# A change to a kernel

A Trainium2 kernel in Tile for eight cores. Each change is traced through the code before it is run; then its result is given, and at the end why.

## The inputs

From the reference program:

~~~python
D_MODEL = 1024
BATCH = 1
SEQ = 1024
DEPTH = 2
N_A = DEPTH // 2
N_B = DEPTH - N_A
HEAD_DIM = 64
N_HEADS = D_MODEL // HEAD_DIM
N_META = 16
BLOCK = 128
PAD = BLOCK - N_META
D_DECAY_LORA = max(32, int(round(1.8 * D_MODEL ** 0.5 / 32)) * 32)
D_AAA_LORA = max(32, int(round(1.8 * D_MODEL ** 0.5 / 32)) * 32)
D_MV_LORA = max(32, int(round(1.3 * D_MODEL ** 0.5 / 32)) * 32)
D_GATE_LORA = max(32, int(round(0.6 * D_MODEL ** 0.8 / 32)) * 32)
D_FF = int(math.ceil(8 * D_MODEL / 3 / 256)) * 256
CONV_WIDTH = 3
GN_EPS = 64e-5
RMS_EPS = 1e-6
kernel_name = "yoco_rwkv7_stickbreaking_hybrid"
~~~

The reference program's inputs, by name, type and shape, before any split over the cores:

~~~text
x: bfloat16 [1, 1024, 1024]
meta_tokens: bfloat16 [16, 1024]
norm_mix_g: bfloat16 [2, 1024]
norm_ffn_g: bfloat16 [2, 1024]
ffn_up: bfloat16 [2, 1024, 5632]
ffn_conv_w: bfloat16 [2, 3, 5632]
ffn_conv_b: bfloat16 [2, 5632]
ffn_down: bfloat16 [2, 2816, 1024]
rw_mix: bfloat16 [1, 6, 1024]
rw_wr: bfloat16 [1, 1024, 1024]
rw_wk: bfloat16 [1, 1024, 1024]
rw_wv: bfloat16 [1, 1024, 1024]
rw_wo: bfloat16 [1, 1024, 1024]
rw_w0: bfloat16 [1, 1024]
rw_w1: bfloat16 [1, 1024, 64]
rw_w2: bfloat16 [1, 64, 1024]
rw_a0: bfloat16 [1, 1024]
rw_a1: bfloat16 [1, 1024, 64]
rw_a2: bfloat16 [1, 64, 1024]
rw_g1: bfloat16 [1, 1024, 160]
rw_g2: bfloat16 [1, 160, 1024]
rw_kk: bfloat16 [1, 1024]
rw_ka: bfloat16 [1, 1024]
rw_rk: bfloat16 [1, 16, 64]
rw_lnx_g: bfloat16 [1, 1024]
rw_lnx_b: bfloat16 [1, 1024]
rw_v0: bfloat16 [0, 1024]
rw_v1: bfloat16 [0, 1024, 32]
rw_v2: bfloat16 [0, 32, 1024]
kv_norm_g: bfloat16 [1024]
sb_wk: bfloat16 [1024, 1024]
sb_wv: bfloat16 [1024, 1024]
sb_wq: bfloat16 [1, 1024, 1024]
sb_wo: bfloat16 [1, 1024, 1024]
final_norm_g: bfloat16 [1024]
~~~

## The kernel

This version passes the check below. Parts that the changes do not touch are left out, as marked.

~~~python
from contextlib import ExitStack
import numpy as np
import concourse.bass as bass
from concourse import mybir
from concourse.kernels.custom_comms.mesh import tile_mesh_alltoall_device
from concourse.libnrt import PhysicalAddress, get_dma_mask_from_physical, logical_to_physical_core_id
AF = mybir.ActivationFunctionType
OP = mybir.AluOpType
BF = mybir.dt.bfloat16
HF = mybir.dt.float16
F32 = mybir.dt.float32
G8 = [list(range(8))]
L, D, NM, T, NC_ = 1040, 1024, 16, 130, 8
E0 = T + 4
E1 = T + 2
FF, F2 = 2816, 5632
C = 64
NCH = 17
LP = NCH * C
NPAIR = 9
LN2 = float(np.log(2.0))
GN_EPS, RMS_EPS = 64e-5, 1e-6
def input_shard_spec():
    ax = ("core_a", "core_b", "hbm")
    return {
        "rw_kk": (None, ax),
        "rw_ka": (None, ax),
        "rw_rk": (None, ax, None),
        "rw_lnx_g": (None, ax),
        "rw_lnx_b": (None, ax),
    }
def _consts():
# ... lines 33 to 39 left out
    i64 = ((p % 64) == np.arange(64)[None, :]).astype(np.float32)
    nst = -(p > c).astype(np.float32)
    nstc = -(p <= c).astype(np.float32)
    am = (p < c).astype(np.float32)
    parts = dict(ident=ident, mask=np.concatenate([lt, le, lt, le, gt], 1), bones=bones, i64=i64, nst=nst, nstc=nstc, nbg=-30000.0 * (1.0 - am), neg=-np.ones((128, 128), np.float32))
    offs, cols, o = {}, [], 0
    for k, v in parts.items():
        offs[k] = (o, v.shape[1])
        cols.append(v)
        o += v.shape[1]
    return np.ascontiguousarray(np.concatenate(cols, 1).astype(np.float16)), offs
def kernel(tc, ins, outs):
    nc = tc.nc
    V, A, P, PE = nc.vector, nc.scalar, nc.gpsimd, nc.tensor
# ... lines 54 to 56 left out
    def evac(out, in_):
        flip[0] ^= 1
        if flip[0]:
            A.copy(out, in_)
        else:
            V.tensor_copy(out, in_)
# ... lines 63 to 66 left out
    with cpool as cp, wpool as wp:
        def slab_rows(w2d, k0, n=4, gate=None, gate_fn=None):
            t = wp.tile([128, 4, 1024], BF, name="slab", tag="slab")
            if gate is not None:
                (gate_fn or P.tensor_copy)(t[0:1, 0, 0:1], gate)
            nc.sync.dma_start(out=t[:, 0:n, :], in_=w2d[k0 * 128:(k0 + n) * 128, :].rearrange("(k p) n -> p k n", p=128))
            return t
        def slab_cols(w2d, c0, gate=None):
            t = wp.tile([128, 8, 512], BF, name="slabc", tag="slab")
            if gate is not None:
                P.tensor_copy(t[0:1, 0, 0:1], gate)
            nc.sync.dma_start(out=t[:], in_=w2d[:, c0:c0 + 512].rearrange("(k p) n -> p k n", p=128))
            return t
        def two(w2d, gate=None, gate_fn=None):
            return [slab_rows(w2d, 0, gate=gate, gate_fn=gate_fn), slab_rows(w2d, 4)]
        def ksl(slabs, kt, m):
            return slabs[kt // 4][:, kt % 4, m * 128:(m + 1) * 128]
        cst = cp.tile([128, cnp.shape[1]], HF, name="cst")
        A.dma_start(out=cst[:, 0:128], in_=cdram[:, 0:128])
        A.preload_act_table_set("natural_log_exp_and_others")
        def cc(name):
            o, n = coff[name]
            return cst[:, o:o + n]
        ident = cc("ident")
        identb = cp.tile([128, 128], BF, name="identb")
        V.tensor_copy(identb[:], ident)
        ones = cp.tile([128, 128], BF, name="ones")
        V.memset(ones[:], 1.0)
        mb = cp.tile([128, E0], BF, name="mb")
        V.memset(mb[:], 1.0)
        V.memset(mb[:, 0:2], 0.0)
        epsr = cp.tile([128, 1], F32, name="epsr")
        V.memset(epsr[:], RMS_EPS)
        epsg = cp.tile([128, 1], F32, name="epsg")
        V.memset(epsg[:], GN_EPS)
        bkk = cp.tile([128, 1], F32, name="bkk")
        V.memset(bkk[:], 10.0 * LN2)
        H = cp.tile([128, 8, E0], F32, name="H")
        VT = cp.tile([128, 112], F32, name="VT")
        CV = [cp.tile([128, 4, 44], F32, name=f"CV{i}") for i in range(2)]
        YG = cp.tile([128, 4 + LP], HF, name="YG")
# ... lines 108 to 111 left out
        for nme in "kvrg":
            rcv[nme] = rp.tile([128, LP], HF, name=f"r_{nme}")
            P.memset(rcv[nme][:, L:LP], 0.0)
        rwa = rp.tile([128, 2, LP], HF, name="r_wa")
# ... lines 116 to 118 left out
        AR = p1.tile([128, 2, LP], BF, name="AR")
        ARc = AR[:].rearrange("p a (c s) -> p a c s", s=C)
        PP = p1.tile([128, NCH, C + 1], F32, name="PP")
        aF = p1.tile([128, NCH, C], HF, name="aF")
        bt = p1.tile([128, NCH, C], BF, name="bt")
        kt = p1.tile([128, NCH, C], BF, name="kt")
        bh = p1.tile([128, NCH, C], HF, name="bh")
        kh = p1.tile([128, NCH, C], HF, name="kh")
        bvb = p1.tile([128, LP], HF, name="bvb")
        SS = p1.tile([128, NCH + 1, C], HF, name="SS")
# ... lines 129 to 133 left out
        ET = mybir.EngineType
        with tc.sbuf_pool(name="p0", bufs=1) as sp, tc.psum_pool(name="q0", bufs=8) as pp, tc.manual_schedule(engines={ET.PE, ET.Activation, ET.DVE, ET.SP}):
            def bank(dt=F32):
                return pp.tile([128, 512 if dt is F32 else 1024], dt, name="bk", tag="bk")
            xa = sp.tile([128, 1024], BF, name="xa")
            xm = sp.tile([22, 1024], BF, name="xm")
            offx = nc.s_assert_within(pid * T - 20 * s1, 0, 890, skip_runtime_bounds_check_because="core 0 starts at 0, core 7 at 890")
            xin = ins["x"][0]
            vA = sp.tile([64, 128], BF, name="vA")
            vB = p1.tile([32, 128], BF, name="vB")
            vC = sp.tile([5, 128], BF, name="vC")
# ... lines 145 to 149 left out
            w1t = sp.tile([128, 8, 64], BF, name="w1t")
            a1t = sp.tile([128, 8, 64], BF, name="a1t")
            g1t = sp.tile([128, 8, 160], BF, name="g1t")
            w2t = sp.tile([65, 1024], BF, name="w2t")
            a2t = sp.tile([65, 1024], BF, name="a2t")
# ... lines 155 to 160 left out
            def vec(t, nm, r0, n):
                nc.sync.dma_start(out=t[r0:r0 + n, :], in_=ins[nm][:].flatten().rearrange("(r p) -> r p", p=128))
# ... lines 163 to 175 left out
            vt = sp.tile([128, 64], F32, name="vt")
            vtb = sp.tile([128, 64], BF, name="vtb")
# ... lines 178 to 180 left out
            sq = sp.tile([128, 1024], BF, name="sq")
            ss = sp.tile([128, 2], F32, name="ss")
            V.memset(ss[:], 1.0)
            A.activation(sq[:], xa[:], AF.Square, accum_out=ss[:, 0:1])
            nm_ = sp.tile([22, 1024], HF, name="nm_")
            V.scalar_tensor_tensor(nm_[:], xm[:], 1.0, xm[:], OP.mult, OP.mult, accum_out=ss[0:22, 1:2])
            rs = sp.tile([128, 2], F32, name="rs")
            A.activation(rs[:], ss[:], AF.Ln, scale=1.0 / D, bias=epsr[:])
            A.activation(rs[:], rs[:], AF.Exp, scale=-0.5)
            na = sp.tile([128, 1024], HF, name="na")
            V.tensor_scalar(na[:], xa[:], rs[:, 0:1], None, OP.mult)
            V.tensor_scalar(nm_[:], xm[:], rs[0:22, 1:2], None, OP.mult)
            def vb(i, n, k=8):
                return vtb[:, i:i + k].unsqueeze(2).to_broadcast([128, k, n])
            xpn = sp.tile([128, 8, 154], HF, name="xpn")
            V.memset(xpn[:, :, 0:4], 0.0)
# ... lines 197 to 212 left out
            xpr = sp.tile([128, 8, 154], BF, name="xpr")
# ... lines 214 to 225 left out
            ng = sp.tile([128, 8, T], HF, name="ng")
            dx = sp.tile([128, 8, T], HF, name="dx")
            V.tensor_copy(ng[:], xpn[:, :, bass.ds(off + 4, T)])
            V.tensor_tensor(dx[:], xpn[:, :, bass.ds(off + 3, T)], ng[:], OP.subtract)
            def mix_tile():
                return sp.tile([128, 8, T], HF, name="mx", tag="mx", bufs=4)
            def mixed_v(i):
                m = mix_tile()
                for k in range(8):
                    V.scalar_tensor_tensor(m[:, k, :], dx[:, k, :], vt[:, 16 + 8 * i + k:17 + 8 * i + k], ng[:, k, :], OP.mult, OP.add)
                return m
            def mixed_a(i):
                m = mix_tile()
                for k in range(8):
                    A.activation(m[:, k, :], dx[:, k, :], AF.Copy, scale=vt[:, 16 + 8 * i + k:17 + 8 * i + k])
                V.tensor_tensor(m[:], m[:], ng[:], OP.add)
                return m
            def mixed_p(i):
                m = mix_tile()
                P.tensor_tensor(m[:], dx[:], vb(16 + 8 * i, T), OP.mult)
                P.tensor_tensor(m[:], m[:], ng[:], OP.add)
                return m
            sndt = [wp.tile([128, 4096], HF, name="slabh", tag="slab") for _ in range(2)]
            snd = {}
# ... lines 250 to 253 left out
            def a2a(nme):
                tile_mesh_alltoall_device(tc, by8(rcv[nme]), snd[nme], replica_groups=G8)
# ... lines 256 to 264 left out
            tw = sp.tile([65, T], HF, name="tw")
            ta = sp.tile([65, T], HF, name="ta")
# ... lines 267 to 271 left out
            for ia, (nme, w2, tt, sc) in enumerate((("w", w2t, tw, -0.5 * float(np.exp(-0.5))), ("a", a2t, ta, -0.5))):
                tmp = sp.tile([128, 8, T], F32, name="tmp", bufs=2)
                for g in range(3):
                    m0, n = 3 * g, min(3, 8 - 3 * g)
                    b = bank()
                    for j in range(n):
                        PE.matmul(b[:, j * T:(j + 1) * T], w2[:, (m0 + j) * 128:(m0 + j + 1) * 128], tt[:], start=True, stop=True)
                    A.activation(tmp[:, m0:m0 + n, :], b[:, 0:n * T].rearrange("p (m t) -> p m t", m=n), AF.Tanh, scale=0.5)
                V.tensor_scalar(swa[:, ia], tmp[:], sc, sc, OP.mult, OP.add)
            tile_mesh_alltoall_device(tc, rwa[:, :, 0:L].rearrange("p a (r t) -> p a r t", r=8), swa, "R P a S F -> S P a R F", replica_groups=G8)
            xg = mixed_a(5)
            def proj(dst, slabs, src, g0=0, g1=3):
                for g in range(g0, g1):
                    m0, n = 3 * g, min(3, 8 - 3 * g)
                    b = bank()
                    for j in range(n):
                        for k in range(8):
                            PE.matmul(b[:, j * T:(j + 1) * T], ksl(slabs, k, m0 + j), src[:, k, :], start=(k == 0), stop=(k == 7))
                    A.copy(dst[:, m0:m0 + n, :], b[:, 0:n * T].rearrange("p (m t) -> p m t", m=n))
# ... lines 291 to 303 left out
            gs = wp.tile([128, 4096], BF, name="slabg", tag="slab")
            g2a, g2b = gs[:, 0:1024], gs[0:32, 1024:2048]
            cvr = gs[0:88, 2048:2560].rearrange("p (l a t) -> p l a t", l=2, a=2)
            tg1 = p1.tile([128, T], HF, name="tg1")
            tg2 = p1.tile([32, T], HF, name="tg2")
            A.activation(tg1[:], b[:, 0:T], AF.Tanh, scale=0.5)
            A.activation(tg2[:], b2[0:32, 0:T], AF.Tanh, scale=0.5)
            wv = [slab_rows(ins["rw_wv"][0], 0, gate=tg2[0:1, 0:1], gate_fn=A.copy)]
            V.tensor_scalar(tg1[:], tg1[:], 0.5, 0.5, OP.mult, OP.add)
            V.tensor_scalar(tg2[:], tg2[:], 0.5, 0.5, OP.mult, OP.add)
            A.preload_act_table_set("natural_log_exp_and_others")
            proj(snd["r"], wr, xr, 0, 2)
# ... lines 316 to 328 left out
            cum = wp.tile([128, 2048], F32, name="slabf", tag="slab")[:, 0:LP]
            Pinv = wp.tile([128, 2048], F32, name="slabf", tag="slab")[:, 0:LP].rearrange("p (c s) -> p c s", s=C)
            rn = wp.tile([128, 2048], F32, name="slabf", tag="slab")[:, 0:LP]
            hb = wp.tile([128, 4096], HF, name="slabh", tag="slab")
# ... lines 333 to 335 left out
            cumc = cum.rearrange("p (c s) -> p c s", s=C)
            V.tensor_tensor_scan(cum, fl(kh), rwa[:, 0, :], 0.0, OP.mult, OP.add)
            A.activation(PP[:, :, 1:C + 1], cumc, AF.Exp)
            A.activation(Pinv, cumc, AF.Exp, scale=-1.0)
            k2 = wp.tile([128, 4096], HF, name="slabh", tag="slab")[:, 0:LP].rearrange("p (c s) -> p c s", s=C)
            k2f = k2.rearrange("p c s -> p (c s)")
            kam = sp.tile([128, 2], F32, name="kam")
            V.tensor_scalar(kam[:, 0:1], kav, -1.0, None, OP.mult)
            V.tensor_scalar(kam[:, 1:2], kav, -1.0, 1.0, OP.mult, OP.add)
            t1 = aF
            V.tensor_scalar(by8(fl(t1)), by8(rwa[:, 1, :]), kam[:, 0:1], kam[:, 1:2], OP.mult, OP.add)
            V.memset(k2[:, L // C, L % C:], 0.0)
            V.tensor_tensor(by8(k2f), by8(rcv["k"]), by8(fl(t1)), OP.mult)
            for o, n in pieces:
                b = bank()
                PE.matmul(b[:, 0:n], cc("bones"), fl(ksq)[:, o:o + n], start=True, stop=True)
                V.tensor_scalar(rn[:, o:o + n], b[:, 0:n], 1e-24, float(2.0 ** 20), OP.max, OP.mult)
            for sl in (slice(0, 512), slice(512, LP)):
                A.activation(rn[:, sl], rn[:, sl], AF.Ln)
                A.activation(rn[:, sl], rn[:, sl], AF.Exp, scale=-0.5, bias=bkk[:])
            def keys1(lo, hi):
                V.scalar_tensor_tensor(kknf[:, lo:hi], rcv["k"][:, lo:hi], kkv, rn[:, lo:hi], OP.mult, OP.mult)
                hl = min(hi, L)
                V.tensor_tensor(nbf[:, lo:hl], kknf[:, lo:hl], rwa[:, 1, lo:hl], OP.mult)
            def keys2(lo, hi):
                c0, c1 = lo // C, hi // C
                V.tensor_tensor(aF[:, c0:c1], kkn[:, c0:c1], PP[:, c0:c1, 0:C], OP.mult)
                A.copy(ARc[:, 0, c0:c1], aF[:, c0:c1])
                V.tensor_tensor(bt[:, c0:c1], nb[:, c0:c1], Pinv[:, c0:c1], OP.mult)
                V.tensor_tensor(kt[:, c0:c1], k2[:, c0:c1], Pinv[:, c0:c1], OP.mult)
            def keys3(lo, hi):
                c0, c1 = lo // C, hi // C
                V.tensor_tensor(ARc[:, 1, c0:c1], rv["r"][:, c0:c1], PP[:, c0:c1, 1:C + 1], OP.mult)
            def keys4(lo, hi):
                c0, c1 = lo // C, hi // C
                V.tensor_tensor(bh[:, c0:c1], nb[:, c0:c1], Ph[:, c0:c1], OP.mult)
                V.tensor_tensor(kh[:, c0:c1], k2[:, c0:c1], Ph[:, c0:c1], OP.mult)
# ... lines 373 to 377 left out
            for kh_ in range(2):
                for g in range(3):
                    m0, n = 3 * g, min(3, 8 - 3 * g)
                    for j in range(n):
                        for k in range(4 * kh_, 4 * kh_ + 4):
                            PE.matmul(bvs[g][:, j * T:(j + 1) * T], ksl(wv, k, m0 + j), xv[:, k, :], start=(k == 0 and j == 0), stop=(k == 7), skip_group_check=True)
                    if kh_:
                        A.copy(snd["v"][:, m0:m0 + n, :], bvs[g][:, 0:n * T].rearrange("p (m t) -> p m t", m=n))
            a2a("v")
            brk = p1.tile([128, 128], HF, name="brk")
            mones = p1.tile([128, 128], HF, name="mones")
            cen = p1.tile([128, 128], HF, name="cen")
            gl = p1.tile([128, LP], HF, name="gl")
            bog = p1.tile([128, LP], HF, name="bog")
            V.tensor_scalar(brk[:], cc("bones"), rkv, None, OP.mult)
            V.tensor_scalar(mones[:], cc("bones"), 1.0 / 64, None, OP.mult)
            V.scalar_tensor_tensor(cen[:], cc("bones"), -1.0 / 64, ident, OP.mult, OP.add)
            def gate():
                for g in range(3):
                    m0, n = 3 * g, min(3, 8 - 3 * g)
                    b = b1()
                    for j in range(n):
                        PE.matmul(b[:, j * T:(j + 1) * T], g2a[:, (m0 + j) * 128:(m0 + j + 1) * 128], tg1[:], start=True, stop=False)
                        PE.matmul(b[:, j * T:(j + 1) * T], g2b[:, (m0 + j) * 128:(m0 + j + 1) * 128], tg2[:], start=False, stop=True)
                    A.copy(snd["g"][:, m0:m0 + n, :], b[:, 0:n * T].rearrange("p (m t) -> p m t", m=n))
                    yield
                a2a("g")
                wo0.extend(two(ins["rw_wo"][0], rcv["g"][0:1, 0:1]))
                yield
# ... lines 407 to 429 left out
        with ExitStack():
# ... lines 431 to 433 left out
            with tc.sbuf_pool(name="p1b", bufs=5) as st, tc.psum_pool(name="q1b", bufs=8) as pp:
                def b1(dt=F32):
                    return pp.tile([128, 512 if dt is F32 else 1024], dt, name="b1", tag="b1")
                load = {"A": 0.0, "V": 0.0}
                def ev(out, in_, cols):
                    ca, cv = load["A"] + cols * 0.83 + 60, load["V"] + cols * 1.04 + 65
                    if ca <= cv:
                        load["A"] = ca
                        A.copy(out, in_)
                    else:
                        load["V"] = cv
                        V.tensor_copy(out, in_)
                def mm(out, l, r, start=False):
                    PE.matmul(out, l, r, start=start, stop=True, skip_group_check=True)
                hsl = [slice(64 * h, 64 * h + 64) for h in range(2)]
                def scan_chunk(c, QG):
                    j = c % 2
                    b = b1()
                    for h in range(2):
                        mm(b[hsl[h], 0:64], ident[hsl[h], hsl[h]], QG[hsl[h], j, 2, :], True)
                    for h in range(2):
                        mm(b[hsl[h], 0:64], QG[hsl[h], j, 0, :], SS[hsl[h], c, :])
                    V.scalar_tensor_tensor(SS[:, c + 1, :], SS[:, c, :], PP[:, c, C:C + 1], b[:, 0:64], OP.mult, OP.add)
                    load["V"] += 200
                fin = ((0, 512), (512, 384), (896, 192))
                def bonus(g):
                    o, n = fin[g]
                    bb = b1()
                    PE.matmul(bb[:, 0:n], brk[:], bvb[:, o:o + n], start=True, stop=True)
                    bo = st.tile([128, 512], HF, name="bo", bufs=1)
                    V.tensor_tensor(bo[:, 0:n], bb[:, 0:n], rcv["v"][:, o:o + n], OP.mult)
                    V.scalar_tensor_tensor(bog[:, o:o + n], bo[:, 0:n], lbv, rcv["g"][:, o:o + n], OP.add, OP.mult)
                    load["V"] += 2 * n
                    yield
                def finish(g, y):
                    o, n = fin[g]
                    yc = b1()
                    PE.matmul(yc[:, 0:n], cen[:], y[:, 0:n], start=True, stop=True)
                    y2 = st.tile([128, 512], BF, name="y2", bufs=2)
                    A.activation(y2[:, 0:n], yc[:, 0:n], AF.Square)
                    yg = st.tile([128, 512], HF, name="yg", bufs=2)
                    V.tensor_tensor(yg[:, 0:n], yc[:, 0:n], gl[:, o:o + n], OP.mult)
                    yield
                    va = b1()
                    PE.matmul(va[:, 0:n], mones[:], y2[:, 0:n], start=True, stop=True)
                    rs2 = st.tile([128, 512], F32, name="rs2", bufs=2)
                    A.activation(rs2[:, 0:n], va[:, 0:n], AF.Ln, bias=epsg[:])
                    rs3 = st.tile([128, 512], HF, name="rs3", bufs=2)
                    A.activation(rs3[:, 0:n], rs2[:, 0:n], AF.Exp, scale=-0.5)
                    yield
                    V.tensor_tensor(yg[:, 0:n], yg[:, 0:n], rs3[:, 0:n], OP.mult)
                    V.tensor_tensor(YG[:, 4 + o:4 + o + n], yg[:, 0:n], bog[:, o:o + n], OP.add)
                ys = [None] * 3
                def pair(p):
# ... lines 488 to 491 left out
                    MK = st.tile([128, 2, 5, 64], HF, name="MK", bufs=9)
                    for d in range(2):
                        b = b1()
                        bv = b[:, 0:320].rearrange("p (a t) -> p a t", a=5)
                        for o in (0, 2, 4):
                            for c in range(nch):
# ... lines 498 to 501 left out
                                else:
                                    mm(bv[hsl[c], 4, :], AR[hs, 0, tt], btf[hs, tt])
                        V.tensor_tensor(MK[0:n, d], bv[0:n], cc("mask")[0:n].rearrange("p (a t) -> p a t", a=5), OP.mult)
                    load["V"] += 800
                    yield
                    def np_tile():
                        b = b1()
                        return b[:, 0:384].rearrange("p (h a t) -> p h a t", h=2, a=3), st.tile([128, 2, 3, 64], HF, name="NP", bufs=14)
# ... lines 510 to 516 left out
                    for c in range(nch):
                        mm(bv[hsl[c], :, 2, :], ident[hsl[c], hsl[c]], cc("i64")[hsl[c]].unsqueeze(1).to_broadcast([64, 2, 64]))
                    ev(cur[0:n], bv[0:n], 384)
                    yield
                    for it in range(1, 5):
# ... lines 522 to 533 left out
                        if it == 3:
                            TM = st.tile([128, 2, 4, 64], HF, name="TM", bufs=6)
# ... lines 536 to 545 left out
                    TX = st.tile([128, 2, 2, 64], HF, name="TX", bufs=6)
                    UW = st.tile([128, 2, 128], HF, name="UW", bufs=6)
                    QG = st.tile([128, 2, 4, 64], HF, name="QG", bufs=8)
# ... lines 549 to 565 left out
                    for i in range(6):
                        if nch == 1 and i in (0, 2, 3):
                            continue
                        for d in range(2):
                            for c in range(nch):
                                hs, rs_ = hsl[c ^ d], hsl[c]
                                U, W = UW[rs_, d, 0:64], UW[rs_, d, 64:128]
# ... lines 573 to 584 left out
                def scan():
                    for c in range(NCH - 1):
                        while c // 2 not in qgs:
                            yield
                        scan_chunk(c, qgs[c // 2])
                        scanned[0] = c + 1
                        yield
                def post(p, n, nch, QG):
                    yield
                    g = 0 if p < 4 else 1 if p < 7 else 2
                    if ys[g] is None:
                        ys[g] = st.tile([128, 512], HF, name="ysb", bufs=3)
                    b = b1()
                    o = (p - (0, 4, 7)[g]) * 128
                    for j in range(nch):
# ... lines 600 to 602 left out
                        for h in range(2):
                            mm(b[hsl[h], 64 * j:64 * j + 64], SS[hsl[h], 2 * p + j, :], AR[hsl[h], 1, tt])
                    V.tensor_tensor(ys[g][:, o:o + n].rearrange("p (a t) -> p a t", t=64), b[:, 0:n].rearrange("p (a t) -> p a t", t=64), QG[:, 0:nch, 3, :], OP.add)
                    load["V"] += 200
                    if p in (3, 6, 8):
# ... lines 608 to 637 left out
        def a2a_tokens(sp, bank, src_ap, ne, name):
            wb = bank()
            for _ in range(9):
                PE.matmul(wb[:, 0:3 * ne], ones[:], src_ap[:, 0:3, :], start=True, stop=True)
            r = sp.tile([128, 8, ne], HF, name="rcv" + name)
            tile_mesh_alltoall_device(tc, r[:], src_ap, replica_groups=G8)
            return r
        def windows(buf, start, ne):
            a = buf[:, start:start + ne].unsqueeze(1).to_broadcast([128, 8, ne])
            return bass.AP(a.tensor, a.offset, [a.ap[0], [T, 8], [1, ne]])
        def add_proj(sp, bank, slabs, src, hv, ne):
            for g in range(3):
                m0, n = 3 * g, min(3, 8 - 3 * g)
                b = bank()
                for j in range(n):
                    for k in range(8):
                        PE.matmul(b[:, j * ne:(j + 1) * ne], ksl(slabs, k, m0 + j), src[:, k, :], start=(k == 0), stop=(k == 7))
                V.tensor_tensor(hv[:, m0:m0 + n, :], hv[:, m0:m0 + n, :], b[:, 0:n * ne].rearrange("p (m t) -> p m t", m=n), OP.add)
        def rstd(sp, bank, hv, ne, warm=0, keep=None, inv=None):
            b = bank()
            sq = sp.tile([128, 8, E0], BF, name="sqn")
# ... lines 659 to 663 left out
            for _ in range(warm):
                PE.matmul(wb[:, 0:3 * ne], ones[:], sq[:, 0:3, 0:ne], start=True, stop=True)
            r = keep if keep is not None else sp.tile([128, E0], F32, name="rstd")
            lg = inv if inv is not None else r
            A.activation(lg[:, 0:ne], b[:, 0:ne], AF.Ln, scale=1.0 / D, bias=epsr[:])
            A.activation(r[:, 0:ne], lg[:, 0:ne], AF.Exp, scale=-0.5)
            if inv is not None:
                A.activation(inv[:, 0:ne], lg[:, 0:ne], AF.Exp, scale=0.5)
            return r
        def prescaled(sp, hv, gi, ne, name):
            t = sp.tile([128, 8, ne], F32, name=name)
            for k in range(8):
                V.tensor_scalar(t[:, k, :], hv[:, k, :], VT[:, gi + k:gi + k + 1], None, OP.mult)
            return t
        def normed(out, hg, r, ne):
            for k in (0, 2, 4, 6):
                V.tensor_tensor(out[:, k:k + 2, :], hg[:, k:k + 2, :], r[:, 0:ne].unsqueeze(1).to_broadcast([128, 2, ne]), OP.mult)
        fw = {}
        def ffn_loads(lay, n0=0, n1=17, gate=None):
            up, dn = ins["ffn_up"][lay], ins["ffn_down"][lay]
            cb, dsl = fw.setdefault(lay, ({}, {}))
            for n, i in list(enumerate((0, 5, 6, "d0", 1, 7, "d1", 2, 8, "d2", 3, 9, "d3", 4, 10, "d4", "d5")))[n0:n1]:
                gt = gate if n < 10 else None
                if isinstance(i, int):
                    cb[i] = slab_cols(up, 512 * i, gt)
                else:
                    j = int(i[1])
                    dsl[j] = slab_rows(dn, 4 * j, min(4, 22 - 4 * j), gate=gt)
        def ffn(lay, hv, ne, mask, extra=None, idle=None):
# ... lines 693 to 698 left out
            with tc.sbuf_pool(name="ff", bufs=1) as sp, tc.psum_pool(name="fq", bufs=5) as pp, tc.manual_schedule(engines={mybir.EngineType.Activation, mybir.EngineType.Pool}):
                def bank():
                    return pp.tile([128, 512], F32, name="bk", tag="bk")
                hg = prescaled(sp, hv, 16 + 8 * lay, ne, "hg")
                hb = sp.tile([128, 8, ne], BF, name="hb")
# ... lines 704 to 716 left out
                hn = sp.tile([128, 8, ne], HF, name="hn")
                normed(hn, hg, r, ne)
                act = sp.tile([128, 22, no], HF, name="act")
                acc = [pp.tile([128, 512], F32, name=f"acc{i}", bufs=1) for i in range(3)]
                w = CV[lay]
                def conv(m):
                    if m in pre:
                        b = sp.tile([128, ne], F32, name=f"u{m}")
# ... lines 725 to 729 left out
                    t = sp.tile([128, no], F32, name="cv", bufs=8)
                    A.activation(t[:], b[:, 2:ne], AF.Identity, scale=w[:, 2, m:m + 1], bias=w[:, 3, m:m + 1])
                    V.scalar_tensor_tensor(t[:], b[:, 1:ne - 1], w[:, 1, m:m + 1], t[:], OP.mult, OP.add)
                    V.scalar_tensor_tensor(t[:], b[:, 0:no], w[:, 0, m:m + 1], t[:], OP.mult, OP.add)
                    return t
                def gated(i, tg, tv):
                    sg = sp.tile([128, no], F32, name="sg", bufs=4)
                    A.activation(sg[:], tg[:], AF.Silu)
                    V.tensor_tensor(act[:, i, :], sg[:], tv[:], OP.mult)
                def down(i):
                    for m in range(8):
                        PE.matmul(acc[m // 3][:, (m % 3) * no:(m % 3) * no + no], dsl[i // 4][:, i % 4, m * 128:(m + 1) * 128], act[:, i, :], start=(i == 0 and m % 3 == 0), stop=(i == 21), skip_group_check=True)
                hist = []
                for i in range(22):
# ... lines 744 to 757 left out
                for g in range(3):
                    n = min(3, 8 - 3 * g)
                    V.tensor_tensor(ho[:, 3 * g:3 * g + n, :], ho[:, 3 * g:3 * g + n, :], acc[g][:, 0:n * no].rearrange("p (m t) -> p m t", m=n), OP.add)
            return ho
        with tc.sbuf_pool(name="w0", bufs=1) as sp, tc.psum_pool(name="w0q", bufs=4) as pp:
            bank = lambda: pp.tile([128, 512], F32, name="bk", tag="bk")
            yr = a2a_tokens(sp, bank, windows(YG, 0, E0), E0, "y")
            add_proj(sp, bank, wo0, yr, H, E0)
        _d=nc.dram_tensor('dbg_H1',[128, 8, 134],F32,kind='Internal')
# ... lines 767 to 769 left out
        rkq = rp.tile([128, 2, L], HF, name="r1_kq")
        rcv = {"v": rp.tile([128, L], HF, name="r1_v"), "k": rkq[:, 0, :], "q": rkq[:, 1, :]}
        OG = rp.tile([128, 2 + L], HF, name="OG")
        V.memset(OG[:, 0:2], 0.0)
        rlast = rp.tile([128, E0], F32, name="rlast")
        rinv = rp.tile([128, E0], F32, name="rinv")
        skq = rp.tile([128, 2, 8, T], HF, name="skq")
        s1v = rp.tile([128, 8, T], HF, name="s1v")
# ... lines 778 to 780 left out
        def load_qkv():
            for n, w in (("k", ins["sb_wk"]), ("q", ins["sb_wq"][0]), ("v", ins["sb_wv"])):
                wsb[n] = []
                for i in range(2):
                    t = wp2.tile([128, 4, 1024], BF, name=f"w2_{n}{i}")
                    P.tensor_copy(t[0:1, 0, 0:1], H[0:1, 7, 0:1])
                    nc.sync.dma_start(out=t[:], in_=w[i * 512:(i + 1) * 512, :].rearrange("(k p) n -> p k n", p=128))
                    wsb[n].append(t)
        h2 = ffn(0, H, E0, None, load_qkv)
        wo1 = two(ins["sb_wo"][0])
        _d=nc.dram_tensor('dbg_H2',[128, 8, 132],F32,kind='Internal')
        nc.gpsimd.dma_start(out=_d[:],in_=h2)
        with tc.sbuf_pool(name="qk", bufs=1) as sp, tc.psum_pool(name="qkp", bufs=7) as pp, tc.manual_schedule(engines={mybir.EngineType.Activation}):
            bank = lambda: pp.tile([128, 512], F32, name="bk", tag="bk")
            ho = h2[:, :, 2:E1]
            xkv = sp.tile([128, 8, T], HF, name="xkv")
            xq = sp.tile([128, 8, T], HF, name="xq")
# ... lines 798 to 802 left out
            rr = sp.tile([128, T], F32, name="rr")
            V.tensor_tensor(rr[:], r[:, 0:T], rinv[:, 4:4 + T], OP.mult)
            for nme, src in (("k", xkv), ("q", xq), ("v", xkv)):
# ... lines 806 to 809 left out
                for k, g in todo:
                    m0, n = gs[g]
                    for j in range(n):
                        PE.matmul(bs[g][:, j * T:(j + 1) * T], ksl(wsb[nme], k, m0 + j), src[:, k, :], start=(k == 0 and j == 0), stop=(k == 7), skip_group_check=True)
                for (m0, n), b in zip(gs, bs):
                    bv = b[:, 0:n * T].rearrange("p (m t) -> p m t", m=n)
# ... lines 816 to 823 left out
        hsl = [slice(64 * h, 64 * h + 64) for h in range(2)]
        nkb = 9
        tail0 = 1024
        tn = L - tail0
        lead = {g: (q0 + qn - 1) // 128 for g, (q0, qn) in enumerate(groups)}
        def mm(out, l, r, start=False):
            PE.matmul(out, l, r, start=start, stop=True, skip_group_check=True)
        with tc.sbuf_pool(name="at", bufs=1) as sp, tc.manual_schedule(engines={mybir.EngineType.Activation, mybir.EngineType.PE, mybir.EngineType.DVE, mybir.EngineType.Pool}):
            vtok = sp.tile([128, 9, 128], HF, name="vtok")
            units = {}
            zer = sp.tile([128, 512], HF, name="zer")
            V.memset(zer[:], 0.0)
            with tc.psum_pool(name="atp", bufs=3) as pp:
                ssum = sp.tile([128, 2, nkb - 1, tn], HF, name="ssum")
                tails = {}
                Dv, es, ex = {}, {}, {}
                def prefix(g, kb):
                    q0, qn = groups[g]
                    qs, n, ls, sb_ = units[g, kb]
                    first = kb == lead[g]
                    for h in range(2):
                        mm(Dv[g][:, h, qs - q0:qn], cc("nst"), sb_[:, h, :], first and (h == 0 or g < 2))
                def exponent(g, kb):
                    q0, qn = groups[g]
                    qs, n, ls, sb_ = units[g, kb]
                    es[g, kb] = e = sp.tile([128, 2, 384], F32, name="e", bufs=6)
                    V.tensor_tensor(e[:, :, 0:n], Dv[g][:, :, qs - q0:qn], ls, OP.subtract)
                def advance(g, kb):
                    q0, qn = groups[g]
                    qs, n, ls, sb_ = units[g, kb]
                    if kb > 0:
                        for h in range(2):
                            mm(Dv[g][:, h, qs - q0:qn], cc("nstc"), sb_[:, h, :])
                        prefix(g, kb - 1)
                def weights(g, kb):
                    n = units[g, kb][1]
                    ex[g, kb] = wt = sp.tile([128, 2, 384], HF, name="wt", bufs=4)
                    A.activation(wt[:, :, 0:n], es.pop((g, kb))[:, :, 0:n], AF.Exp)
                def unit(i, parts):
                    z = pp.tile([128, 2, 512], F32, name="z2")
                    off, cols = 0, []
                    for part in parts:
                        if part == "tail":
                            for h in range(2):
                                mm(z[:, h, off + 8 * tn:off + nkb * tn], zer[:, 0:128], zer[:, 0:tn], True)
                            for kb in range(nkb):
                                kn = min(128, L - 128 * kb)
                                for h in range(2):
                                    mm(z[0:kn, h, off + kb * tn:off + (kb + 1) * tn], rcv["k"][hsl[h], 128 * kb:128 * kb + kn], rcv["q"][hsl[h], tail0:L], kb == 0)
                            for h in range(2):
                                mm(z[0:tn, h, off + 8 * tn:off + nkb * tn], ident[0:tn, 0:tn], cc("nbg")[0:tn, 0:tn])
                            n = nkb * tn
                        else:
                            g, kb = part
# ... lines 878 to 880 left out
                            for h in range(2):
                                mm(z[:, h, off:off + n], rcv["k"][hsl[h], 128 * kb:128 * kb + 128], rcv["q"][hsl[h], qs:qs + n], True)
                            if 128 * kb >= q0:
                                for h in range(2):
                                    mm(z[:, h, off:off + 128], ident, cc("nbg"))
                        cols.append((part, off, n))
                        off += n
                    ls = sp.tile([128, 2, off], HF, name=f"ls{i}")
                    sb_ = sp.tile([128, 2, off], HF, name=f"sb{i}")
                    s32 = sp.tile([128, 2, 512], F32, name="s32", bufs=4)
                    A.activation(s32[:, :, 0:off], z[:, :, 0:off], AF.Softplus)
                    V.tensor_tensor(ls[:], s32[:, :, 0:off], z[:, :, 0:off], OP.subtract)
                    P.tensor_copy(sb_[:], s32[:, :, 0:off])
                    for part, o, n in cols:
                        if part == "tail":
                            tails["ls"], tails["sb"] = ls[:, :, o:o + n], sb_[:, :, o:o + n].rearrange("p h (k t) -> p h k t", t=tn)
                        else:
                            g, kb = part
                            units[part] = (max(groups[g][0], 128 * kb), n, ls[:, :, o:o + n], sb_[:, :, o:o + n])
                def vt(b, g):
                    ks = range(8 * g, min(9, 8 * g + 8))
                    for k in ks:
                        n = min(128, L - 128 * k)
                        PE.transpose(b[0:n, (k % 8) * 128:(k % 8) * 128 + 128], rcv["v"][:, 128 * k:128 * k + n], ident)
                    n = 128 if g == 0 else 16
                    A.copy(vtok[0:n, ks[0]:ks[-1] + 1, :], b[0:n, 0:128 * len(ks)].rearrange("p (k c) -> p k c", c=128))
                order = [[(2, 6), (2, 5)], [(1, 3)], [(2, 7), (1, 5), "tail"], [(2, 4), (2, 3)], [(1, 4), (2, 2)], [(1, 2)], [(0, 2), (0, 1)], [(1, 1)], [(2, 1), (2, 0)], [(1, 0)], [(0, 0)]]
                ld = 3
                for i, parts in enumerate(order):
                    unit(i, parts)
                    if i == 0:
                        vb_ = [pp.tile([128, 1024], HF, name=f"vb{g}", bufs=1) for g in range(2)]
                        idle = vb_[1]
                    if i == 3:
                        vt(vb_[0], 0)
                        vt(vb_[1], 1)
                        wm = pp.tile([128, 512], F32, name="vb1", bufs=1)
                        Dv[2] = pp.tile([128, 2, 256], F32, name="vb0", bufs=1)
                    if i == 4:
                        prefix(2, 7)
                    if i in (7, 9):
                        advance(2, 7 if i == 7 else 6)
                    if i in (5, 7, 9):
                        exponent(2, 7 - (i - 5) // 2)
                    if i > 4:
                        for _ in range(1 if i < 10 else 5):
                            mm(wm[:], zer[:, 0:128], zer[:], True)
                    for _ in range(2):
                        if i > 0 and ld < 8:
                            ffn_loads(1, ld, ld + 1, rcv["v"][0:1, 0:1])
                            ld += 1
                sv, lst = tails["sb"], tails["ls"]
                P.memset(ssum[:, :, nkb - 2, :], 0.0)
                P.tensor_copy(ssum[0:tn, :, nkb - 2, :], sv[0:tn, :, nkb - 1, :])
                for kb in range(nkb - 3, -1, -1):
                    P.tensor_tensor(ssum[:, :, kb, :], ssum[:, :, kb + 1, :], sv[:, :, kb + 1, :], OP.add)
                A.preload_act_table_set("natural_log_exp_and_others")
                Dv[1] = pp.tile([128, 2, 512], F32, name="z2")
                Dv[0] = pp.tile([128, 2, 512], F32, name="z2")
                O2 = pp.tile([128, 2, 512], F32, name="z2")
                OO = [pp.tile([128, 512], F32, name="vb1", bufs=1), O2[:, 0, :]]
                DT = O2[:, 1, :]
                begun = set()
                def output(g, kb):
                    q0, qn = groups[g]
                    qs, n, ls, sb_ = units[g, kb]
                    c0 = qs - q0
                    wt = ex.pop((g, kb))
                    if g < 2:
                        for h in range(2):
                            mm(OO[g][hsl[h], c0:qn], vtok[:, kb, hsl[h]], wt[:, h, 0:n], (g, h) not in begun)
                            begun.add((g, h))
                    else:
                        for i in range(c0 // 128, 2):
                            for h in range(2):
                                mm(OO[i][hsl[h], 384:512], vtok[:, kb, hsl[h]], wt[:, h, 128 * i - c0:128 * i - c0 + 128], (i, h) not in begun)
                                begun.add((i, h))
                def tail1():
                    dv = DT[:, 0:2 * nkb * tn].rearrange("p (h k t) -> p h k t", h=2, t=tn)
                    mm(dv[:, :, 0:nkb - 1, :], cc("nst"), sv[:, :, 0:nkb - 1, :], True)
                    mm(dv[:, :, nkb - 1, :], cc("nst")[0:tn, :], sv[0:tn, :, nkb - 1, :])
                    mm(dv[:, :, 0:nkb - 1, :], cc("neg"), ssum[:])
                def tail15():
                    et = sp.tile([128, 2, nkb * tn], F32, name="et")
                    V.tensor_tensor(et[:], DT[:, 0:2 * nkb * tn].rearrange("p (h k) -> p h k", h=2), lst, OP.subtract)
                    wtt = sp.tile([128, 2, nkb, tn], HF, name="wtt")
                    A.activation(wtt[:], et[:].rearrange("p h (k t) -> p h k t", t=tn), AF.Exp)
                    return wtt
                def tail2(wtt):
                    o = DT[:, 320:320 + 2 * tn].rearrange("p (h t) -> p h t", h=2)
                    for kb in range(nkb):
                        kn = min(128, L - 128 * kb)
                        mm(o, vtok[0:kn, kb, :], wtt[0:kn, :, kb, :])
                    for h in range(2):
                        A.copy(OG[hsl[h], 2 + tail0:2 + L], o[hsl[h], h, :])
                early = [(2, 7), (2, 6), (2, 5)]
                seq = [(1, 5), (2, 4), (1, 4), (0, 2), (1, 3), (2, 3), (0, 1), (1, 2), (2, 2), "t", (0, 0), (1, 1), (2, 1), (1, 0), (2, 0)]
                advance(2, 5)
                prefix(1, lead[1])
                for st in early:
                    weights(*st)
                late = list(early)
                for st in seq:
                    if st == (1, 4):
                        prefix(0, lead[0])
                    if st == (1, 2):
                        tail1()
                    if st == "t":
                        wtt = tail15()
                    else:
                        exponent(*st)
                        advance(*st)
                        weights(*st)
                        late.append(st)
                    for _ in range(2 if len(late) > 2 else 1):
                        if len(late) > 1:
                            output(*late.pop(0))
                    if st == (1, 0):
                        tail2(wtt)
                for st in late:
                    output(*st)
                q1, n1 = groups[1]
                V.tensor_copy(OG[:, 2 + q1:2 + q1 + n1], OO[1][:, 0:n1])
                A.copy(OG[:, 2:2 + n1], OO[0][:, 0:n1])
                q2 = groups[2][0]
                for i in range(2):
                    (V.tensor_copy if i else A.copy)(OG[:, 2 + q2 + 128 * i:130 + q2 + 128 * i], OO[i][:, 384:512])
        _d=nc.dram_tensor('dbg_OG',[128, 1040],BF,kind='Internal')
        nc.gpsimd.dma_start(out=_d[:],in_=OG[:,2:2+L])
        with tc.sbuf_pool(name="w1", bufs=1) as sp, tc.psum_pool(name="w1q", bufs=4) as pp:
            bank = lambda: pp.tile([128, 512], F32, name="bk", tag="bk")
            orr = a2a_tokens(sp, bank, windows(OG, 0, E1), E1, "o")
            ffn_loads(1, 8, 17, orr[0:1, 0, 0:1])
            add_proj(sp, bank, wo1, orr, h2, E1)
        rstack.close()
        _d=nc.dram_tensor('dbg_H3',[128, 8, 132],F32,kind='Internal')
        nc.gpsimd.dma_start(out=_d[:],in_=h2)
        mb1 = cp.tile([128, E1], BF, name="mb1")
        V.tensor_copy(mb1[:], mb[:, bass.ds(2 * s1, E1)])
        gpc = tc.sbuf_pool(name="gather", bufs=1)
        gp = gpc.__enter__()
        ga = [gp.tile([65, 8, 2, 256], BF, name=f"ga{i}") for i in range(4)]
        h4 = ffn(1, h2, E1, mb1[:], idle=lambda: [P.memset(t[:], 0.0) for t in ga])
        with tc.sbuf_pool(name="fin", bufs=1) as sp, tc.psum_pool(name="finq", bufs=6) as pp:
            bank = lambda dt=F32: pp.tile([128, 512 if dt is F32 else 1024], dt, name="bk", tag="bk")
            gh = sp.tile([128, 8, T], BF, name="gh")
# ... lines 1027 to 1029 left out
            sq = sp.tile([128, 8, T], BF, name="sqf")
            rb = bank()
            for k0, k1 in ((0, 3), (3, 6), (6, 8)):
                A.activation(sq[:, k0:k1, :], h4[:, k0:k1, :], AF.Square)
                for k in range(k0, k1):
                    for t in range(2):
                        PE.matmul(rb[0:65, t:t + 1], sq[:, k, 65 * t:65 * t + 65], ones[:, 0:1], start=(k == 0 and t == 0), stop=(k == 7), skip_group_check=True)
            for k in range(8):
                for t in range(2):
                    PE.transpose(bt[k // 2][0:65, t * 256 + (k % 2) * 128:t * 256 + (k % 2) * 128 + 128], gh[:, k, 65 * t:65 * t + 65], identb[:])
            rt = sp.tile([65, 2], F32, name="rt")
            A.activation(rt[:], rb[0:65, 0:2], AF.Ln, scale=1.0 / D, bias=epsr[0:65])
            A.activation(rt[:], rt[:], AF.Exp, scale=-0.5)
            om = [sp.tile([65, 2, 256], BF, name=f"om{i}") for i in range(4)]
            for i in range(4):
# ... lines 1045 to 1074 left out
~~~

## The check

Each version is built for the chip and then run in the instruction-level simulator with its race detector on. The run must end, and the outputs must be finite and agree with the reference within bounds. A version can fail by a data race, a semaphore race, a deadlock, NaN or inf, wrong values, a read of memory that it has not written, or a refusal by the build. The simulator fills memory that was never written with NaN and refuses most reads of bytes that still belong to an earlier tile. Tile gives a tile its slot at its first write; tiles of one tag take their slots in the order in which the code first writes them, while other ready work may be reordered; a deadlock over slots is found when the kernel is built.

## Change 1, to the kernel above

~~~diff
--- before.py
+++ after.py
@@ -918,24 +918,34 @@
                         Dv[2] = pp.tile([128, 2, 256], F32, name="vb0", bufs=1)
                     if i == 4:
                         prefix(2, 7)
+                    if i == 7:
+                        sv, lst = tails["sb"], tails["ls"]
+                        P.memset(ssum[:, :, nkb - 2, :], 0.0)
+                        P.tensor_copy(ssum[0:tn, :, nkb - 2, :], sv[0:tn, :, nkb - 1, :])
+                        for kb in range(nkb - 3, -1, -1):
+                            P.tensor_tensor(ssum[:, :, kb, :], ssum[:, :, kb + 1, :], sv[:, :, kb + 1, :], OP.add)
                     if i in (7, 9):
                         advance(2, 7 if i == 7 else 6)
                     if i in (5, 7, 9):
                         exponent(2, 7 - (i - 5) // 2)
-                    if i > 4:
-                        for _ in range(1 if i < 10 else 5):
-                            mm(wm[:], zer[:, 0:128], zer[:], True)
+                    if i == 9:
+                        dv = wm[:, 0:2 * nkb * tn].rearrange("p (h k t) -> p h k t", h=2, t=tn)
+                        mm(dv[:, :, 0:nkb - 1, :], cc("nst"), sv[:, :, 0:nkb - 1, :], True)
+                        mm(dv[:, :, nkb - 1, :], cc("nst")[0:tn, :], sv[0:tn, :, nkb - 1, :])
+                        mm(dv[:, :, 0:nkb - 1, :], cc("neg"), ssum[:])
+                        et = sp.tile([128, 2, nkb * tn], F32, name="et")
+                        V.tensor_tensor(et[:], wm[:, 0:2 * nkb * tn].rearrange("p (h k) -> p h k", h=2), lst, OP.subtract)
+                    elif i == 10:
+                        Dv[1] = pp.tile([128, 2, 512], F32, name="z2")
+                        for _ in range(5):
+                            mm(Dv[1][:, 0, :], zer[:, 0:128], zer[:], True)
+                    elif i > 4:
+                        mm(wm[:], zer[:, 0:128], zer[:], True)
                     for _ in range(2):
                         if i > 0 and ld < 8:
                             ffn_loads(1, ld, ld + 1, rcv["v"][0:1, 0:1])
                             ld += 1
-                sv, lst = tails["sb"], tails["ls"]
-                P.memset(ssum[:, :, nkb - 2, :], 0.0)
-                P.tensor_copy(ssum[0:tn, :, nkb - 2, :], sv[0:tn, :, nkb - 1, :])
-                for kb in range(nkb - 3, -1, -1):
-                    P.tensor_tensor(ssum[:, :, kb, :], ssum[:, :, kb + 1, :], sv[:, :, kb + 1, :], OP.add)
                 A.preload_act_table_set("natural_log_exp_and_others")
-                Dv[1] = pp.tile([128, 2, 512], F32, name="z2")
                 Dv[0] = pp.tile([128, 2, 512], F32, name="z2")
                 O2 = pp.tile([128, 2, 512], F32, name="z2")
                 OO = [pp.tile([128, 512], F32, name="vb1", bufs=1), O2[:, 0, :]]
@@ -955,22 +965,11 @@
                             for h in range(2):
                                 mm(OO[i][hsl[h], 384:512], vtok[:, kb, hsl[h]], wt[:, h, 128 * i - c0:128 * i - c0 + 128], (i, h) not in begun)
                                 begun.add((i, h))
-                def tail1():
-                    dv = DT[:, 0:2 * nkb * tn].rearrange("p (h k t) -> p h k t", h=2, t=tn)
-                    mm(dv[:, :, 0:nkb - 1, :], cc("nst"), sv[:, :, 0:nkb - 1, :], True)
-                    mm(dv[:, :, nkb - 1, :], cc("nst")[0:tn, :], sv[0:tn, :, nkb - 1, :])
-                    mm(dv[:, :, 0:nkb - 1, :], cc("neg"), ssum[:])
-                def tail15():
-                    et = sp.tile([128, 2, nkb * tn], F32, name="et")
-                    V.tensor_tensor(et[:], DT[:, 0:2 * nkb * tn].rearrange("p (h k) -> p h k", h=2), lst, OP.subtract)
-                    wtt = sp.tile([128, 2, nkb, tn], HF, name="wtt")
-                    A.activation(wtt[:], et[:].rearrange("p h (k t) -> p h k t", t=tn), AF.Exp)
-                    return wtt
                 def tail2(wtt):
                     o = DT[:, 320:320 + 2 * tn].rearrange("p (h t) -> p h t", h=2)
                     for kb in range(nkb):
                         kn = min(128, L - 128 * kb)
-                        mm(o, vtok[0:kn, kb, :], wtt[0:kn, :, kb, :])
+                        mm(o, vtok[0:kn, kb, :], wtt[0:kn, :, kb, :], kb == 0)
                     for h in range(2):
                         A.copy(OG[hsl[h], 2 + tail0:2 + L], o[hsl[h], h, :])
                 early = [(2, 7), (2, 6), (2, 5)]
@@ -983,10 +982,9 @@
                 for st in seq:
                     if st == (1, 4):
                         prefix(0, lead[0])
-                    if st == (1, 2):
-                        tail1()
                     if st == "t":
-                        wtt = tail15()
+                        wtt = sp.tile([128, 2, nkb, tn], HF, name="wtt")
+                        A.activation(wtt[:], et[:].rearrange("p h (k t) -> p h k t", t=tn), AF.Exp)
                     else:
                         exponent(*st)
                         advance(*st)
~~~

### Trace

1. The diff, hunk by hunk.
   - Unit loop, `i == 7`: the `sv, lst` assignment and nine Pool instructions filling `ssum` (SBUF, fp16, [128,2,8,16]) move in from after the loop.
   - `i == 9`: three matmuls write `dv`, a view of `wm` (PSUM tag `vb1`, one bank), then `et` is made and written by VectorE. The `wm` filler of that trip goes.
   - `i == 10`: `Dv[1]` (tag `z2`, two banks, `bufs=3`) is created here and takes the five fillers in its half 0.
   - `i` from 5 to 8: one `wm` filler each, as before.
   - After the loop, the `ssum` block and the `Dv[1]` creation go.
   - `tail1` and `tail15` go; `tail2` gets `kb == 0` as its start argument.
   - In `seq`, the `tail1()` call goes, and `"t"` now makes only `wtt` with an Exp of `et`.

2. Are `tails["sb"]` and `tails["ls"]` set by `i == 7`? `order[2]` is `[(2, 7), (1, 5), "tail"]`, and `unit(2, ...)` sets both. They view `sb2` and `ls2`, each with its own name (`name=f"sb{i}"`), so no later unit takes those bytes. Widths at unit 2: 128 + 128 + 9·16 = 400 columns, within 512. Names are therefore bound five trips earlier.

3. Does `ssum` compute the same sum? The memset clears block 7, and the copy puts `sv[0:16, :, 8, :]` in its first 16 partitions. The loop then runs kb = 6, 5, ..., 0: block 6 = block 7 + `sv` block 7, a middle trip gives block 3 = block 4 + `sv` block 4, and the last gives block 0 = block 1 + `sv` block 1. All eight blocks are written before `mm(..., cc("neg"), ssum[:])` at `i == 9`. Operands are SBUF only, so Pool may run them. The skill's GPSIMD warning is that consecutive Pool instructions do not synchronise different Q7 cores. Every add reads the partition it writes, so each core reads its own output, and the copy covers partitions 0 to 15, all of core 0.

4. Can the new loop variable `kb` disturb anything in the enclosing loop? The loop over `order` uses `i`, `parts` and `ld`. The helpers take `kb` as a parameter or bind it themselves. `dv` differs from `Dv`, and no printed closure reads an outer `dv`. Nothing is shadowed.

5. The three matmuls in `wm`. Columns: 2·9·16 = 288 of 512, one bank. Before them, fillers at i = 5 to 8 wrote all 512 columns and set every bit. The first matmul has start True. The skill's PSUM page states that this clears the bits of the whole bank on the quadrants written; the output has 128 partitions, so all four quadrants. Its own columns, blocks 0 to 7 of both h, get their bits set. The second, on block 8, has no start: bits there are clear, so it overwrites the stale filler zeros. The third adds `neg` times `ssum` on blocks 0 to 7, whose bits are set. That gives precisely what `tail1` put in `DT`. Contraction sizes agree: 128 rows for the first and third, `nst[0:tn]` with `sv[0:tn]` for the second.

6. The read of `wm`. `V.tensor_tensor(et[:], wm[:, 0:288] ..., lst, OP.subtract)` has one PSUM input and one SBUF input, which VectorE allows. Shapes are [128,2,144] on all three. All 288 columns were written. The order between TensorE and VectorE is a dependency through `wm`, which Tile tracks. No filler writes `wm` at i = 10, so nothing overwrites it afterwards.

7. What happens to tag `vb1`, with one slot? Users in write order: `vb_[1]`, `wm`, then `OO[0]`. `OO[0]` is first written by `output(2, 6)` in the first `seq` trip: `late` has four entries, two are popped, (2,7) with c0 = 128 writes only `OO[1]`, and (2,6) with c0 = 0 writes `OO[0]` (group 2 begins at 768 by `tail0` and the 256 width, though the line with `groups` is left out). `OO[0]` needs the VectorE read of `wm` finished. That read needs the third matmul, which needs Pool's `ssum`.

8. Could that chain be a cycle, given that PE, DVE, Activation and Pool keep program order? The Pool work follows unit 7's `sb_` copy. Pool's other waits are slab gates: `ld` goes 3, 4 at i = 1; 5, 6 at i = 2; 7 at i = 3, so all gated loads lie before `i == 7`, and later units' Pool copies already sat behind them. TensorE at `i == 9` waits on Pool instructions from `i == 7`, which need only unit 2 data. VectorE's `et` stands after unit 9's subtraction and `exponent(2, 5)`, and before unit 10's subtraction; its inputs precede it everywhere. There is no backward edge.

9. Tag `z2` next: three slots, two banks each, six banks; with `vb0` and `vb1` that makes eight. Units 0 to 10 write eleven tiles, then `Dv[1]` is the twelfth, first written by a filler after unit 10. It needs unit 8's slot, freed by Softplus and by unit 8's subtraction, both earlier in their queues. Then `O2` is first written in trip (1,5) through `OO[1]`, and `Dv[0]` at (1,4) by `prefix(0, 2)`. Those take the slots of units 9 and 10, so three live tiles hold three slots. The order among the three is unchanged.

10. Does the filler in `Dv[1]` poison the real sums? Five start matmuls set all bits in half 0 with zeros; half 1 stays untouched. Then `advance(2, 5)` writes `Dv[2]`, and `prefix(1, 5)` has `first` true and g < 2, so start is True for both h. Each clears its own bank and writes columns 256 to 384 (group 1 beginning at 384). `prefix(1, 4)` later adds there and overwrites the columns with clear bits. `exponent(1, 5)` reads only the columns from `qs - q0` on. The two halves end alike, and the filler leaves no trace.

11. `tail2` in `DT`, the second bank of `O2`. With `tail1` gone, nothing earlier starts this bank, so bits left by a unit's `z` could have been added to. `kb == 0` supplies start True: 128 rows, 128 output partitions, columns 320 to 352. Trips kb = 1 to 7 add, and kb = 8 adds with 16 rows. `OO[1]` is in the first bank, so the clear spares it. The copies read only these columns.

12. `et` and `wtt`: `et` is written at `i == 9`, read by the Exp at `"t"`; `tail2(wtt)` runs after (1,0), which follows `"t"` in `seq`. Both keep their sizes and pool, so space is unchanged.

13. Weighing: no fault was found. The riskiest new access is the tail group in `wm`, a bank full of stale filler bits with `OO[0]` waiting for it; it is closed by the start True of `mm(dv[:, :, 0:nkb - 1, :], cc("nst"), ..., True)` and by the `et` read preceding every `OO[0]` write. The missing start in `DT` is closed by `kb == 0`. The parts of `unit` left out do not bear on the moved lines. A pass is forecast.

Verdict before the run: it passes the check (chance of passing: 93 in 100).

### Result

The version passed the check.

## Why change 1 passed

A near version read memory that it had not written, or went out of bounds:

~~~text
concourse.bass_interp.WorkerFailure: Worker process crashed during simulation: 1 (exit code 1), 2 (exit code 1), 3 (exit code 1), 4 (exit code 1), 5 (exit code 1), 6 (exit code 1), 7 (exit code 1), 8 (exit code 1)
Worker 1 raised RuntimeError: Attempt to read data for psum tensor z2_3932 (id: 264) accessed memory that's potentially conflicting with
- z2_3893 (line 863, id: 260)
(The other workers' errors are in this exception's `raised`, and on stderr.)
~~~

From that version to this one:

~~~diff
--- before.py
+++ after.py
@@ -970,5 +970,5 @@
                     for kb in range(nkb):
                         kn = min(128, L - 128 * kb)
-                        mm(o, vtok[0:kn, kb, :], wtt[0:kn, :, kb, :])
+                        mm(o, vtok[0:kn, kb, :], wtt[0:kn, :, kb, :], kb == 0)
                     for h in range(2):
                         A.copy(OG[hsl[h], 2 + tail0:2 + L], o[hsl[h], h, :])
~~~

The easiest place to break was `DT`, the second bank of `O2`. The old `tail1` opened that bank with a start matmul, and `tail2` then wrote columns 320 to 352 without one, overwriting where the bits were clear. Change 1 moves the tail sums to `wm`, so nothing else opens `DT`. The bank keeps the bits and data that an earlier `z2` tile left.

The line that keeps it right is `mm(o, vtok[0:kn, kb, :], wtt[0:kn, :, kb, :], kb == 0)`. By the Trainium skill's PSUM page, a first matmul with start clears the bank's bits on the quadrants written, and one without start adds wherever a bit is set. Its output covers all 128 partitions, so all four quadrants are cleared.

The near version differs only in lacking that argument. Its message says that data read for one `z2` tile may conflict with another `z2` tile: an accumulating matmul reads its destination, and those bytes still belonged to the older tile. The message names no instruction of `tail2`, but the start argument there is the only difference and it removes the refusal, so the refused read is the first matmul of `tail2` adding into `O2`. The older tile was made at line 863; counting back from the left-out lines 878 to 880, that is `z = pp.tile([128, 2, 512], F32, name="z2")` in `unit`.

In `wm` the `True` of the first `dv` matmul only clears the bits left by the fillers, whose data there are zeros of `wm` itself.

On a chip. No chip run of this version is shown, and a pass in the simulator leaves that open.

The trace in hindsight. The forecast was right. Step 11 decided it: it named the removed `tail1` as the bank's opener, the leftover bits, and `kb == 0` as the cure, which the near version's run bears out. Steps 5 and 6 close the bit and read risks in `wm` from printed lines. Step 9 stands: eleven units use three slots in turn, so `Dv[1]` takes the slot of unit 8, and `O2` and `Dv[0]`, in the order of their first writes, take those of units 9 and 10. Step 7 and step 10 took the bounds of `groups`, a left-out line, as inferred; the pass agrees with them. The result settles the slot and queue doubts of steps 7 to 9.

To carry over. When a change moves the matmul group that opened a PSUM bank elsewhere, check that the first matmul left in that bank now carries the start flag, and that its output covers the quadrants whose bits it must clear.
